# A change to a kernel

A Trainium2 kernel in Tile. Each change is traced through the code before it is run; then its result is given, and at the end why.

## The inputs

From the reference program:

~~~python
D_MODEL = 2048
BATCH = 1
SEQ = 256
DEPTH = 1
DEC_BATCH = 1
DEC_SEQ = 512
PAST_LEN = 128
H_A = 8
DK_A = 128
DV_A = 128
W_A = H_A * DV_A
CONV_DIM = 2 * H_A * DK_A + H_A * DV_A
KCONV = 5
CHUNK = 64
H_B = 8
Q_LORA = 1536
KV_LORA = 512
D_NOPE = 128
D_ROPE = 64
DV_B = 128
W_B = H_B * DV_B
Q_BLOCK = 128
ROPE_THETA = 10000.0
EPS = 1e-6
IN_SPLITS = (CONV_DIM, W_A, H_A, H_A, H_A, H_A, Q_LORA, KV_LORA, D_ROPE, W_B, D_MODEL, D_MODEL)
N_IN = sum(IN_SPLITS)
kernel_name = 'hybrid_gdn_mla_gated_encoder'
_drawn_inputs = setup_inputs
def setup_inputs(seed: int = 0) -> dict:
    key = jax.random.key(seed)
    ks = jax.random.split(key, 24)
    nrm = lambda k, shape, fan: jax.random.normal(k, shape, jnp.float32) * (fan ** -0.5)
    gain = lambda k, shape: 1.0 + 0.02 * jax.random.normal(k, shape, jnp.float32)
    def dt_bias(k):
        dt = jnp.exp(jax.random.uniform(k, (DEPTH, H_A), jnp.float32) * (math.log(0.1) - math.log(0.001)) + math.log(0.001))
        return dt + jnp.log(-jnp.expm1(-dt))
    def a_log(k):
        return jnp.log(jax.random.uniform(k, (DEPTH, H_A), jnp.float32, 1.0, 16.0))
    return {
        'x_prompt': jax.random.normal(ks[0], (BATCH, SEQ, D_MODEL), jnp.float32),
        'x_sample': jax.random.normal(ks[1], (DEC_BATCH, DEC_SEQ, D_MODEL), jnp.float32),
        'norm_in': gain(ks[2], (DEPTH, D_MODEL)),
        'w_in': nrm(ks[3], (DEPTH, D_MODEL, N_IN), D_MODEL),
        'conv_w': nrm(ks[4], (DEPTH, KCONV, CONV_DIM), KCONV),
        'a_log_f': a_log(ks[5]),
        'dt_bias_f': dt_bias(ks[6]),
        'a_log_b': a_log(ks[7]),
        'dt_bias_b': dt_bias(ks[8]),
        'o_norm_a': gain(ks[9], (DEPTH, DV_A)),
        'q_a_norm': gain(ks[10], (DEPTH, Q_LORA)),
        'w_q_b': nrm(ks[11], (DEPTH, Q_LORA, H_B * (D_NOPE + D_ROPE)), Q_LORA),
        'kv_a_norm': gain(ks[12], (DEPTH, KV_LORA)),
        'w_kv_b': nrm(ks[13], (DEPTH, KV_LORA, H_B * (D_NOPE + DV_B)), KV_LORA),
        'w_pa': nrm(ks[14], (DEPTH, W_A, D_MODEL), W_A),
        'w_pb': nrm(ks[15], (DEPTH, W_B, D_MODEL), W_B),
        'w_out': nrm(ks[16], (DEPTH, D_MODEL, D_MODEL), D_MODEL),
        'norm_f': gain(ks[17], (D_MODEL,)),
    }
def setup_inputs(seed=0):
    import zlib
    import numpy as np
    out = dict(_drawn_inputs(seed))
    spreads = {}
    factors = {'norm_in': 5.514, 'o_norm_a': 28.193, 'q_a_norm': 8.0, 'kv_a_norm': 8.0, 'norm_f': 7.974}
    for name, (base, spread) in spreads.items():
        noise = np.random.default_rng([zlib.crc32(name.encode()), seed]).standard_normal(out[name].shape)
        drawn = base * np.exp(spread * noise) if base else spread * noise
        out[name] = __import__('jax').numpy.asarray(drawn.astype(out[name].dtype))
    for name, factor in factors.items():
        out[name] = (out[name] * factor).astype(out[name].dtype)
    return out
~~~

## The kernel

This version passes the check below. Parts that the changes do not touch are left out, as marked.

~~~python
from contextlib import ExitStack
import numpy as np
import concourse.bass as bass
import concourse.tile as tile
from concourse import mybir
F32 = mybir.dt.float32
F32R = mybir.dt.float32r
AF = mybir.ActivationFunctionType
ALU = mybir.AluOpType
AX = mybir.AxisListType
PSUM = bass.MemoryType.PSUM
DRAM = bass.MemoryType.DRAM
P = 128
T = 768
NS = 512
D = 2048
KT = D // P
H = 8
NCH = T // P
SEQS = ((0, 1, 2, 3), (4, 5))
EPS = 1e-6
HALVES = ((0, 512), (512, 256))
HT = T // 2
CW = 512
WAIT = 2300.0
STEP = 3000.0
PACE = 46000.0
# ... lines 28 to 41 stand in the diff
        self.tc, self.nc, self.a = tc, tc.nc, a
        self.es = ExitStack()
        self.lo_turn = 0
        self.clock = 0.0
        self.tasks = []
        self.count = 0
        self.last_pe = None
        self.heads_on = False
        self.nosync = mybir.DependencyInfo(mybir.DependencyClass.NoSync, mybir.DependencyReason.DATA)
    def pin(self, ins, cost):
        if self.last_pe is not None:
# ... lines 53 to 58 stand in the diff
        self.pin(ins, 2.5 + (max(n, 2 * m) if rhs.dtype == F32R else 4 * max(n, m)) / 2.4)
    def tr(self, out, in_, identity):
        self.pin(self.nc.tensor.transpose(out, in_, identity), 110)
    def spawn(self, gen, wait=0.0):
        self.count += 1
        self.tasks.append((self.clock + wait, self.count, gen))
    def step_tasks(self, force=False):
# ... lines 66 to 73 left out
        try:
            w = next(t[2])
            self.tasks.append((self.clock + w, t[1], t[2]))
# ... lines 77 to 79 left out
    def run(self, main):
        for want in main:
            while self.step_tasks():
# ... lines 83 to 86 left out
    def pool(self, name, bufs=1, space=None, es=None, side=None):
        kw = {k: v for k, v in (("space", space), ("side", side)) if v is not None}
        if space is None:
            kw["reuse_waits"] = "tile"
        return (es or self.es).enter_context(self.tc.tile_pool(name=name, bufs=bufs, **kw))
    def apsum(self):
        return self.aux.tile([P, 512], F32, name="aps", tag="a")
    def evt(self):
        return self.ev.tile([P, T], F32, name="evt", tag="ev", bufs=3)
    def setup(self):
# ... lines 97 to 101 left out
        self.gin, self.gq, self.gkv, self.ona = cols[:, 0:16], cols[:, 16:28], cols[:, 28:32], cols[:, 32:33]
        self.convw = cols[:, 33:153].rearrange("p (t k) -> p t k", k=5)
        self.nf = cols[:, 153:169]
        self.ngin = c.tile([P, KT], F32, name="ngin")
# ... lines 106 to 112 left out
        self.lat_d = self.dram.tile([16, P, T], F32, name="lat_d")
# ... lines 114 to 134 left out
    def weights7(self, src):
        nc = self.nc
        raw = self.wp.tile([P, CW], F32, name="wraw", tag="wraw", bufs=3)
        nc.sync.dma_start(raw, src)
        raw = raw.rearrange("p (b c) -> p b c", b=4)
        out = []
        hi, lo = (self.wp.tile([P, CW], F32R, name=n, tag=n, bufs=3).rearrange("p (b c) -> p b c", b=4) for n in ("whi", "wlo"))
        nc.scalar.copy(hi[:, 1:], raw[:, 1:])
        nc.vector.tensor_tensor(lo[:, 1:], raw[:, 1:], hi[:, 1:].bitcast(F32), op=ALU.subtract)
        thi, tlo = (self.wq.tile([P, 4, P], F32R, name=n, bufs=2) for n in ("Thi", "Tlo"))
        t = self.scratch()
        tt = lambda o, x, y: nc.vector.tensor_tensor(o, x, y, op=ALU.subtract)
        tt(t[:, 1], raw[:, 0], raw[:, 1])
        tt(t[:, 2], raw[:, 3], raw[:, 0])
        tt(t[:, 0], raw[:, 3], t[:, 1])
        tt(t[:, 3], raw[:, 2], t[:, 0])
        nc.scalar.copy(thi, t)
        nc.gpsimd.tensor_tensor(tlo, t, thi.bitcast(F32), op=ALU.subtract)
        return (hi, lo), (thi, tlo)
    def seven(self, done, ahead):
        nc = self.nc
        n = len(self.sx)
        ps = [self.seven_ps.tile([P, 512], F32, name=f"P{i}")[:, :HT] for i in range(7)]
        for j in range(n):
            ahead()
            w = self.w7.pop(0)
            for p, (g, b, x) in zip(ps, self.SEVEN):
                hi, lo = w[g]
                xh, xl = self.sx[j][x]
                for i, (wt, xt) in enumerate(((hi, xh), (lo, xh), (hi, xl))):
                    self.mm(p, wt[:, b], xt, start=(j == 0 and i == 0), stop=(j == n - 1 and i == 2))
                    yield
            if j in self.after:
                self.after[j]()
        f = [self.feature() for _ in range(2)]
        f11, f21, f12, f22 = f[0][:, :HT], f[0][:, HT:T], f[1][:, :HT], f[1][:, HT:T]
        add = lambda eng, out, a, b: eng.tensor_tensor(out, a, b, op=ALU.add)
        s15 = self.pair()
        s1, s5 = s15[:, 0], s15[:, 1]
        nc.scalar.copy(s1, ps[0])
        add(nc.vector, f11, ps[1], s1)
        add(nc.vector, f12, ps[2], s1)
        add(nc.vector, f22, ps[3], f12)
        nc.scalar.copy(s5, ps[4])
        add(nc.vector, f21, ps[5], f22)
        add(nc.vector, f12, ps[6], f12)
        add(nc.gpsimd, f22, f22, s5)
        add(nc.gpsimd, f12, f12, s5)
        def finish():
            yield 4000
            for i in range(2):
# ... lines 186 to 191 stand in the diff
        for j in range(n):
            xa, xb = (sp.tile([P, T], F32, name=s, bufs=2) for s in ("xa", "xb"))
# ... lines 194 to 224 stand in the diff
        nc.vector.reciprocal(r, r)
        yield 24000
        for c0, m in ((0, 4), (4, 2)):
            bp = self.aux1.tile([P, 512], F32, name="bp")
            for n in range(c0, c0 + m):
                self.mm(bp[:, (n - c0) * P:(n - c0 + 1) * P], r[:, n:n + 1].broadcast_to([P, P]), self.ident, start=True, stop=True)
# ... lines 231 to 234 left out
        cv = self.pool("cv", es=self.ses)
        self.pad = cv.tile([P, 776], F32, name="pad")
        nc.gpsimd.memset(self.pad, 0.0)
    def phase0(self, pairs):
        nc, a = self.nc, self.a
        n = KT // 2
        self.wp = self.pool("wp")
        self.xa = self.pool("xa", es=self.xes, side="right")
        es = ExitStack()
        sp = self.pool("sx", es=es, side="right")
        two = lambda pool, sh, name: tuple(pool.tile(sh, F32R, name=name + x) for x in "hl")
        A = [two(self.xa, [P, HT], f"A{j}") for j in range(n)]
        B = [two(self.xa, [P, 2, HT], f"B{j}") for j in range(n)]
        S = {j: two(self.xa if j < 2 else sp, [P, 4, HT], f"S{j}") for j in list(range(2)) + list(reversed(range(2, n)))}
        self.sxt = [(A[j], B[j], S[j]) for j in range(n)]
        self.sx = []
        for j in range(n):
            d = {"A11": A[j], "A12": tuple(t[:, 0] for t in B[j]), "A22": tuple(t[:, 1] for t in B[j])}
            d.update({s: tuple(t[:, i] for t in S[j]) for i, s in enumerate(("S1", "S2", "S4", "S3"))})
            self.sx.append(d)
        self.wq = self.pool("wq", es=es)
        self.scratch = lambda: self.wq.tile([P, 4, P], F32, name="T", bufs=2)
        self.seven_ps = self.pool("p7", 1, PSUM, es)
        self.aux1 = self.pool("aux1", 1, PSUM, es)
        self.w7 = []
        steps = iter([(i, j) for i, _ in pairs for j in range(n)])
# ... lines 261 to 270 stand in the diff
                prepare()
        def ahead():
            prepare()
            if next(combos, 1) is not None:
                self.startup_done()
        def opened():
            self.startup_done = lambda: None
            ses.close()
# ... lines 279 to 282 left out
            self.sq = self.pool("sq", es=es)
            self.pair = lambda: self.sq.tile([P, 2, HT], F32, name="s15")
            self.feature = lambda: self.sq.tile([P, 776], F32, name="f", bufs=3)
            self.acc = self.sq.tile([P, T], F32, name="acc")
            self.vcol, self.qcol = (self.const.tile([P, NCH], F32, name=n) for n in ("vcol", "qcol"))
            self.one = self.const.tile([P, 1], F32, name="one")
            nc.gpsimd.memset(self.one, 1.0)
# ... lines 290 to 295 stand in the diff
        for i, done in pairs:
# ... lines 297 to 303 stand in the diff
        self.work_pools()
        self.setup2()
        self.xs = []
        for k in range(KT):
            j = k % n
            t1, t2 = (A[j], self.C[j]) if k < n else tuple(tuple(t[:, i] for t in B[j]) for i in range(2))
            self.xs.append([(0, HT) + t1, (512, HT) + t2])
    def rest_of_x(self, k0, S):
        for k in (k0, k0 + 1):
            raw = self.pad[:, 388 * (k % 2):388 * (k % 2) + HT]
            self.nc.sync.dma_start(raw, self.a["xT"][k][:, HT:])
            hi, lo = (t[:, k % 4] for t in S[k // 4])
            self.halves(hi, lo, raw, self.gin[:, k:k + 1])
            self.C.append((hi, lo))
    def first_weights(self):
        m = 4 * 96
        self.w0 = [self.weights(self.a["w0"][:, c * m:(c + 1) * m], m) for c in range(2)]
    def weights(self, src, n=CW, eng=None):
        nc = self.nc
        raw = self.wp.tile([P, CW], F32, name="wraw", tag="wraw", bufs=3)
        nc.sync.dma_start(raw[:, :n], src)
        hi = self.wp.tile([P, CW], F32R, name="whi", tag="whi", bufs=3)
        lo = self.wp.tile([P, CW], F32R, name="wlo", tag="wlo", bufs=3)
        nc.scalar.copy(hi[:, :n], raw[:, :n])
        if eng is None:
            eng = nc.gpsimd if self.lo_turn % 3 or self.heads_on else nc.vector
# ... lines 330 to 332 left out
    def project(self, src, nkt, xs, m=P, chunks=None):
        ps = self.main.tile([P, 1024], F32, name="ps", tag="ps")
        per = CW // P
        for c0 in range(0, nkt, per):
            hi, lo = chunks[c0 // per] if chunks and c0 // per < len(chunks) else self.weights(src[:, c0 * m:(c0 + per) * m], per * m)
# ... lines 338 to 348 left out
    def halves(self, dst_h, dst_l, src, g=None, eng=None):
        nc = self.nc
        if g is None:
            nc.scalar.copy(dst_h, src)
            (eng or nc.vector).tensor_tensor(dst_l, src, dst_h.bitcast(F32), op=ALU.subtract)
        else:
            nc.scalar.activation(dst_h, src, AF.Copy, scale=g)
            nc.vector.scalar_tensor_tensor(dst_l, src, g, dst_h.bitcast(F32), op0=ALU.mult, op1=ALU.subtract)
    def three(self, ps, lhs, rhs, ls, rs, start, stop):
        for i, (l, r) in enumerate(((0, 0), (0, 1), (1, 0))):
            self.mm(ps, lhs[l][ls], rhs[r][rs], start=(start and i == 0), stop=(stop and i == 2))
    def parts(self, t):
        return [(o, n, t[0][:, o:o + n], t[1][:, o:o + n]) for o, n in HALVES]
    def rows(self, col, out):
# ... lines 363 to 376 left out
    def gates(self, ps):
# ... lines 378 to 401 left out
        nc.vector.tensor_tensor(u, u, d, op=ALU.subtract)
        nc.vector.scalar_tensor_tensor(av, av, 0.0, u, op0=ALU.max, op1=ALU.add)
# ... lines 404 to 407 left out
        nc.vector.tensor_tensor(self.glo, gcol, self.ghi.bitcast(F32), op=ALU.subtract)
# ... lines 409 to 411 left out
        for i, m in enumerate((self.mUI, self.mLI, self.SL, self.SU, self.ones, self.ones)):
            o = (i % 2) * 8
            self.mm(cv[:, i], m, gcol[:, :, o:o + 8], start=True, stop=True)
# ... lines 415 to 417 left out
    def conv(self, ct, f):
        nc, pad, w = self.nc, self.pad, self.convw
        for t, n in ((0, NS), (NS, T - NS)):
            c = t + 2 + 4 * (t >= NS)
            nc.vector.tensor_tensor(pad[:, c:c + n], f[:, t:t + n], self.rstd[:, t:t + n], op=ALU.mult)
        yield 2000
# ... lines 424 to 430 stand in the diff
        nc.sync.dma_start(self.qkv_d[ct][:, NS:T], f[:, NS + 4:T + 4])
    def gdn_setup(self):
        nc, gp = self.nc, self.gp
        self.X = [gp.tile([P, NCH, P], F32, name=f"X{d}") for d in range(2)]
# ... lines 435 to 438 left out
    def gdn(self):
        nc, gp, heads, last = self.nc, self.gp, self.heads, -PACE
        for h in range(H):
            heads.append(dict(h=h, prev=heads[-1] if h else None, merged=0, left=4))
        self.spawn(self.gdn_ahead())
        for h, s in enumerate(heads):
            while h > 1 and not heads[h - 2].get("chained"):
                yield 500
            kq = s["kq"] = gp.tile([P, 2, T], F32, name="kq", bufs=2)
            for i, t in enumerate((8 + h, h)):
                nc.sync.dma_start(kq[:, i, :], self.qkv_d[t])
            yield 4000
            while not s.get("decayed") or self.clock < last + PACE or (h and not heads[h - 1].get("placed")):
                yield 500
            last = self.clock
            yield from self.gdn_front(s)
# ... lines 455 to 462 left out
    def gdn_inverse(self, s):
        gp = self.gp
        R = yield from self.gdn_blocks(s)
# ... lines 466 to 482 left out
    def gdn_decays(self, s):
        nc, gp, h = self.nc, self.gp, s["h"]
        E = s["E"] = gp.tile([P, 2, NCH, P], F32, name="E", bufs=3)
        for d in range(2):
            mask = self.minc[d].unsqueeze(1).broadcast_to([P, 3, P])
            for g0 in (0, 3):
                parts = []
# ... lines 490 to 508 left out
        for c0, n, ps in self.tposed(kT):
# ... lines 510 to 540 left out
        for c0, n, ps in self.tposed(s["kq"][:, 1, :]):
# ... lines 542 to 553 left out
        for c0, n, ps in self.tposed(vT):
            nc.vector.tensor_tensor(vs[:, c0:c0 + n, :], ps, sk[:, 0, c0:c0 + n].unsqueeze(2).broadcast_to([P, n, P]), op=ALU.mult)
        s["valued"] = True
    def gdn_blocks(self, s):
        nc, gp = self.nc, self.gp
        U, X, W, V = s["U"], self.X, self.W, self.V
# ... lines 560 to 563 left out
        rows = [slice(32 * b, 32 * b + 32) for b in range(4)]
# ... lines 565 to 583 left out
    def gdn_place(self, s, R):
        nc, X, W = self.nc, self.X, self.W
        cols = [R[:, :, 0:24].rearrange("p a (g d n) -> p d n a g", g=2, d=2)[:, d] for d in range(2)]
        for b in range(4):
            r = slice(32 * b, 32 * b + 32)
            o = 32 * (b % 2)
            dst = [X[1][r, :, r]] + [W[0][r, :, o:o + 32]] * (b < 3)
            for d, t in zip((1, 0), dst):
                nc.scalar.copy(t.rearrange("p n (a g) -> p n a g", g=2), cols[d][r])
            dst = [X[0][r, :, r]] + [W[1][r, :, o:o + 32]] * (b > 0)
            for d, t in zip((0, 1), dst):
                nc.vector.transpose(t, cols[d][r])
    def gdn_merge(self, s, d):
        nc, gp, U, X, W = self.nc, self.gp, s["U"][:, d], self.X[d], self.W[d]
        src = lambda p: slice(64 * p + 32 * d, 64 * p + 32 * d + 32)
        dst = lambda p: slice(64 * p + 32 * (1 - d), 64 * p + 32 * (1 - d) + 32)
        wc = slice(32 * d, 32 * d + 32)
        q1 = self.apsum()
        qs = s["q1s"]
        for p in range(2):
            A, B = src(p), dst(p)
            for n in range(NCH):
                self.mm(q1[B, 32 * n:32 * n + 32], U[A, n, B], W[A, n, wc], start=True, stop=True, tile_position=(A.start, B.start))
        for p in range(2):
            B = dst(p)
# ... lines 609 to 611 left out
        for p in range(2):
            A, B = src(p), dst(p)
# ... lines 614 to 617 left out
        for p in range(2):
            A, B = src(p), dst(p)
# ... lines 620 to 623 left out
        A, B = slice(64 * d, 64 * d + 64), slice(64 * (1 - d), 64 * (1 - d) + 64)
# ... lines 625 to 639 left out
    def gdn_chain(self, s, q, d):
        nc, gp, h, o = self.nc, self.gp, s["h"], s["E"][:, d]
        chunks = SEQS[q] if d == 0 else SEQS[q][::-1]
        S = None
        for step, n in enumerate(chunks):
            first, last = step == 0, step == len(chunks) - 1
# ... lines 646 to 669 left out
            if not last:
# ... lines 671 to 675 left out
                S = new
# ... lines 677 to 685 left out
    def gdn_end(self, s):
# ... lines 687 to 693 left out
        for n in range(NCH):
            nc.scalar.activation(junk, o[0][:, n, :], AF.Square, scale=rq[:, n:n + 1], accum_out=so[:, n:n + 1])
        nc.scalar.activation(so, so, AF.Sqrt, bias=self.eps, scale=1.0 / P)
        f = gp.tile([P, NCH], F32, name="f", bufs=2)
# ... lines 698 to 703 left out
        oa = self.evt()
        for c0, n, ps in self.tposed(o[0].rearrange("p n c -> p (n c)")):
            w = slice(c0 * P, (c0 + n) * P)
            nc.vector.scalar_tensor_tensor(oa[:, w], ps.rearrange("p n c -> p (n c)"), self.ona, sga[:, w], op0=ALU.mult, op1=ALU.mult)
        nc.sync.dma_start(self.oa_d[s["h"]], oa)
    def done(self, t):
        nc = self.nc
        first, dst, func = next(x for x in ((72, self.smb_d, AF.Sigmoid), (56, self.sma_d, AF.Sigmoid), (48, self.sgb_d, AF.Silu),
                                            (32, self.lat_d, None), (24, self.sga_d, AF.Silu), (0, None, None)) if t >= x[0])
        def plain(f):
            f = f[:, :T]
            if func is not None:
                nc.vector.tensor_tensor(f, f, self.rstd, op=ALU.mult)
                nc.scalar.activation(f, f, func)
            nc.sync.dma_start(dst[t - first], f)
# ... lines 719 to 725 stand in the diff
                nc.gpsimd.tensor_tensor(acc, acc, f, op=ALU.add)
            if t in (43, 47):
                yield 12000
                while not self.rooted:
                    yield 1000
# ... lines 731 to 736 stand in the diff
        raws = []
        for i in list(ids) + [None] * 2:
            if i is not None:
                t = self.evt()
                nc.sync.dma_start(t, self.lat_d[i])
                raws.append((i, t))
            if i is None or len(raws) > 2:
                i, t = raws.pop(0)
                hi, lo = place(i)
                self.halves(hi, lo, t, gain[:, i - ids[0]:i - ids[0] + 1])
                self.lat[i] = (hi, lo)
            yield 3500 if i < 12 else 0
    def park(self, i):
        return self.lp.tile([P, T], F32R, name=f"L{i}", tag=f"L{i}")
    def phase1(self):
# ... lines 752 to 755 left out
        yield from self.phase0([(i, (self.done(t), self.done(t + 1))) for i, t in enumerate(PAIRS)])
        self.ges = ExitStack()
        self.gt = self.pool("gt", es=self.ges)
        ps = yield from self.project(a["w0"], KT, self.xs, 96, chunks=self.w0)
# ... lines 760 to 783 left out
    def phase2(self):
# ... lines 785 to 788 left out
        self.lat = {}
        self.kvn = self.qn = self.kdone = False
        drams = lambda name, n, sh: [self.dram.tile(sh, F32, name=f"{name}{i}") for i in range(n)]
        self.kn_d, self.qn_d = drams("kn_d", H, [P, T]), drams("qn_d", H, [P, T])
        self.v_d, self.qr_d = drams("v_d", H, [P, NCH, P]), drams("qr_d", 4, [P, T])
# ... lines 794 to 798 left out
        def q():
            yield from self.latents(range(12), self.gq, lambda i: tuple(cp.tile([P, T], F32R, name=f"c{x}{i}") for x in "hl"))
# ... lines 801 to 818 left out
        for j in range(4):
            acc = [self.main.tile([P, 1024], F32, name="ps", tag="ps"), self.apsum()]
# ... lines 821 to 844 left out
        for j in range(4):
            ps = yield from self.project(a["w_qr"][j], 12, xs)
            raw = self.evt()
# ... lines 848 to 850 left out
        for h in range(H):
            ps = yield from self.project(a["w_qn"][h], 12, xs)
            out(ps, self.rstd, self.qn_d[h])
            if h == 3:
                self.spawn(self.early())
            if h == 6:
                yield lambda: len(self.heads) == H and all(s.get("done") for s in self.heads)
# ... lines 858 to 864 left out
    def load(self, to, i, src, place, name):
        raw = self.evt()
        self.nc.sync.dma_start(raw, src)
        if place is None:
            t = tuple(self.ap.tile([P, T], F32R, name=name + x) for x in "hl")
        else:
            t = (self.park(place), self.park(place + 1))
        self.halves(t[0], t[1], raw, eng=self.nc.gpsimd)
        to[i] = t
    def early(self):
        self.ob_d = self.dram.tile([H, P, T], F32, name="ob_d")
        self.q, self.k, self.qpe = {}, {}, {}
        for to, i, src, place, name in ((self.k, -1, self.kr_d, 0, "kpe"), (self.q, 0, self.qn_d[0], 2, "qn"),
                                        (self.k, 0, self.kn_d[0], 4, "kn"), (self.qpe, 0, self.qr_d[0], 6, "qpe")):
            self.load(to, i, src, place, name)
            yield 4000
    def attention(self):
        nc, a = self.nc, self.a
        ap = self.ap
        sc = float(192) ** -0.5
        q, k, v, qpe, ob = self.q, self.k, {}, self.qpe, {}
        kpe = k[-1]
        def loads(h):
            self.load(q, h, self.qn_d[h], 2 if h % 2 == 0 else None, "qn")
            yield 3000
            self.load(k, h, self.kn_d[h], 4 if h % 2 == 0 else None, "kn")
            yield 3000
            if h % 2 == 0:
                self.load(qpe, h // 2, self.qr_d[h // 2], 6 if h % 4 == 0 else None, "qpe")
        def two(name, sh, bufs):
            return tuple(ap.tile(sh, F32R, name=name + x, bufs=bufs) for x in "hl")
        units = [(h, t0, n, b0) for h in range(H) for t0, n, b0 in ((0, 512, 0), (0, 512, 2), (512, 256, 0))]
        full = slice(0, P)
        def scores(u):
            h, t0, n, b0 = u["u"]
            rows, keys = slice(64 * (h % 2), 64 * (h % 2) + 64), slice(t0, t0 + n)
            u["pr"] = []
            for i in range(2):
                qs = slice(t0 + (b0 + i) * P, t0 + (b0 + i + 1) * P)
                s = self.apsum()[:, :n]
                self.three(s, q[h], k[h], (full, qs), (full, keys), True, False)
                self.three(s, qpe[h // 2], kpe, (rows, qs), (rows, keys), False, True)
                m = ap.tile([P, 1], F32, name="m", bufs=4)
                nc.vector.reduce_max(m, s, axis=AX.X)
                nc.vector.tensor_scalar(m, m, -sc, None, op0=ALU.mult)
                pr = ap.tile([P, 512], F32, name="pr", bufs=6)
                z = ap.tile([P, 1], F32, name="z", bufs=4)
                nc.scalar.activation(pr[:, :n], s, AF.Exp, bias=m, scale=sc, accum_out=z)
                nc.vector.reciprocal(z, z)
# ... lines 914 to 917 left out
                u["pr"].append(pr)
                yield PAUSE
        def transposes(u):
            h, t0, n, b0 = u["u"]
            u["p"] = two("pt", [P, 4, 256], 2)
            for i, pr in enumerate(u["pr"]):
# ... lines 924 to 926 left out
                hi, lo = (t[:, :n // P, i * P:(i + 1) * P] for t in u["p"])
                self.halves(hi, lo, pt[:, :n].rearrange("p (c q) -> p c q", q=P))
                yield PAUSE
        def product(u):
            h, t0, n, b0 = u["u"]
            po = self.apsum()
            for c in range(n // P):
                for i, (l, r) in enumerate(((0, 0), (0, 1), (1, 0))):
                    self.mm(po[:, :256], v[h][l][:, t0 // P + c, :], u["p"][r][:, c, :], start=(c == 0 and i == 0), stop=(c == n // P - 1 and i == 2))
            w = slice(t0 + b0 * P, t0 + b0 * P + 256)
            nc.vector.tensor_tensor(ob[h][:, w], po[:, :256], ob[h][:, w], op=ALU.mult)
            if t0:
                nc.sync.dma_start(self.ob_d[h], ob.pop(h))
            yield PAUSE
        us = [dict(u=u) for u in units]
        for t in range(len(us) + 3):
            if t < len(us):
                h = t // 3
                if t % 3 == 0 and h + 1 < H:
                    self.spawn(loads(h + 1))
                if t % 3 == 1:
                    raw = ap.tile([P, NCH, P], F32, name="rawv")
                    nc.sync.dma_start(raw, self.v_d[h])
                    v[h] = two("v", [P, NCH, P], 2)
                    self.halves(v[h][0], v[h][1], raw, eng=nc.gpsimd)
                    ob[h] = ap.tile([P, T], F32, name="ob", bufs=2)
                    nc.sync.dma_start(ob[h], self.sgb_d[h])
                while not (h in q and h in k and h // 2 in qpe):
                    yield 300
                yield from scores(us[t])
            if 0 <= t - 2 < len(us):
                yield from transposes(us[t - 2])
            if t > 2:
                yield from product(us[t - 3])
        self.aes.close()
        self.les2.close()
        self.attended = True
    def load_halves(self, src, es, name, side=None):
        pool = self.pool(name, es=es, side=side)
        out = []
        for h in range(H):
            raw = self.evt()
            self.nc.sync.dma_start(raw, src[h])
            hi = pool.tile([P, T], F32R, name=f"{name}h{h}")
            lo = pool.tile([P, T], F32R, name=f"{name}l{h}")
            self.halves(hi, lo, raw)
            out.append(self.parts((hi, lo)))
        return out
    def phase3(self):
# ... lines 976 to 978 left out
        self.ap = self.pool("ap", es=self.aes, side="right")
        self.attended = False
        self.spawn(self.attention())
        tp = self.pool("tp", es=self.oes)
        for f in range(16):
            g = tp.tile([P, T], F32, name="g", bufs=2)
            nc.sync.dma_start(g, self.sma_d[f])
            ps = yield from self.project(a["w_pa"][f], 8, self.oa)
            nc.vector.tensor_tensor(g, ps[:, :T], g, op=ALU.mult)
            nc.sync.dma_start(pa_d[f], g)
            if f == LAST:
                yield lambda: self.attended
                op = self.pool("ob", es=bes, side="right")
                ob = [self.operands(op, h) for h in range(4)]
                tp2 = self.pool("tp2", es=tes, side="right")
                def heads():
                    yield 6000
# ... lines 996 to 1003 stand in the diff
                prepare = self.preparer([(a["w_pb7"][j], i) for j in range(8) for i in range(4)])
                prepare()
                prepare()
        self.oes.close()
        self.pes.close()
        ses = ExitStack()
        self.seven_ps = self.pool("p7", 1, PSUM, ses)
        self.feature = self.evt
        self.pair = lambda: tp2.tile([P, 2, HT], F32, name="s15")
        self.after = {}
        self.sx = [self.places(*t) for t in ob]
        mx = self.pool("mx")
        m, raws, sx = [None] * 8, [], [None] * 8
        m_d = self.dram.tile([8, P, HT], F32, name="m_d")
        def mixed(j, i, g, pa):
            def done(f):
                x = raws[j][i]
                nc.vector.tensor_tensor(g, f, g, op=ALU.mult)
                nc.vector.tensor_tensor(x, g, pa, op=ALU.add)
                if i == 0:
                    nc.sync.dma_start(m_d[j], x[:, HT:])
                elif j < 2:
                    yield 2000
                    yield from here(j)
                return
                yield
            return done
        def here(j):
            h = j - 2
            lo = [mx.tile([P, T], F32R, name=f"mX{i}{j}", tag=f"R{i}{j - 1}") for i in range(2)]
            if j < 2:
                hi = [mx.tile([P, T], F32R, name=f"mH{i}{j}") for i in range(2)]
            else:
                hi = [op.tile([P, T], F32R, name=f"mH{i}{j}", tag=f"X{i}{h}" if h < 4 else f"H{i}{h - 4}") for i in range(2)]
            m[j] = lo, hi, (mx if j < 2 else op if h < 4 else np_).tile([P, 2, 3, HT], F32R, name=f"mS{j}", tag=f"S{h}")
            sx[j] = self.places(*m[j])
            return self.combine(raws[j], *m[j])
        for j in range(8):
            raws.append([mx.tile([P, T], F32, name=f"R{i}{j}") if j < 7 else op.tile([P, T], F32, name=f"R{i}7", tag=f"H{i}2") for i in range(2)])
            tiles = [tp2.tile([P, T], F32, name=n, bufs=2) for n in ("g", "pa") * 2]
            srcs = [d[f] for f in (j, j + 8) for d in (self.smb_d, pa_d)]
            loads = iter(zip(tiles, srcs))
            def ahead(n=iter(range(4))):
                prepare()
                for _ in range((0, 1, 1, 2)[next(n)]):
                    nc.sync.dma_start(*next(loads))
            if j == 7:
                self.after = {h: (lambda h=h: self.spawn(here(h + 2))) for h in range(2)}
            yield from self.seven([mixed(j, i, *tiles[2 * i:2 * i + 2]) for i in range(2)], ahead)
        prepare = self.preparer([(a["w_out7"][j], i) for j in range(7) for i in range(8)])
        prepare()
        prepare()
        while self.tasks:
            self.step_tasks(True)
        tes.close()
        np_ = self.pool("np", es=tes, side="right")
        turn = iter(range(99))
        self.scratch = lambda: op.tile([P, 4, P], F32, name="T", tag=f"H{next(turn) % 2}3")
        self.after = {h: (lambda p=p: self.spawn(here(p))) for h, p in ((0, 5), (2, 6), (4, 7))}
        self.spawn(here(4))
        y_d = self.dram.tile([14, P, T], F32, name="y_d")
        acc = self.rstd
        self.pair = lambda: np_.tile([P, 2, HT], F32, name="s15")
        def added(f, xs):
            def done(t):
# ... lines 1069 to 1081 left out
        def last_weights(c, hi, lo):
            raw = self.wp.tile([P, CW], F32, name="wraw", tag="wraw", bufs=3)
# ... lines 1084 to 1098 left out
        for j in range(7):
            xs = []
            def ahead(n=iter(range(8))):
                prepare()
                for i in [next(n) - 6]:
                    if i >= 0:
                        xs.append(op.tile([P, T], F32, name=f"x{i}", tag=f"H{i}2"))
                        nc.sync.dma_start(xs[i], a["xT"][2 * j + i])
# ... lines 1107 to 1126 left out
        def rest_of_m():
            rs = []
            for j in range(10):
                if j < 8:
                    raw = self.evt()[:, :HT]
# ... lines 1132 to 1138 left out
        halves = [(m[k % 8][1][k // 8], m[k % 8][0][k // 8]) for k in range(KT)]
        def end(n, ps, y):
            w = slice(n * P, n * P + P)
            sp = bank()[:, 0:1]
# ... lines 1143 to 1153 left out
            for i, (f, k, t) in enumerate(yT):
                eng = nc.gpsimd if i > 2 else nc.vector
# ... lines 1156 to 1159 left out
        for n in range(NCH):
# ... lines 1161 to 1164 left out
            for k in range(KT):
                self.three(ps, halves[k], ws[k // 2], (full, w), (full, slice((k % 2) * 256, (k % 2) * 256 + 256)), k == 0, k == KT - 1)
                yield
            self.spawn(end(n, ps, y), 2600 if n < 1 else 300)
        while self.tasks:
# ... lines 1170 to 1172 left out
    def preparer(self, steps):
        steps = iter(steps)
        def prepare():
            for src, i in [next(steps, (None, 0))]:
                if src is not None:
                    self.w7.append(self.weights7(src[:, i * CW:(i + 1) * CW]))
        return prepare
    def operands(self, pool, j):
        X, Hi = ([pool.tile([P, T], F32R, name=f"{n}{i}{j}") for i in range(2)] for n in "XH")
        return X, Hi, pool.tile([P, 2, 3, HT], F32R, name=f"S{j}")
    def places(self, X, Hi, S):
        two = lambda i, o: (Hi[i][:, o:o + HT], X[i][:, o:o + HT])
        d = {"A11": two(0, 0), "S3": two(0, HT), "A12": two(1, 0), "A22": two(1, HT)}
        d.update({n: (S[:, 0, i], S[:, 1, i]) for i, n in enumerate(("S1", "S2", "S4"))})
        return d
    def combine(self, raw, X, Hi, S):
        nc = self.nc
# ... lines 1190 to 1210 stand in the diff
        yield from self.phase2()
        yield from self.phase3()
    def emit(self):
        with self.es:
# ... lines 1215 to 1227 left out
def host(inp):
    g = {k: np.asarray(v) for k, v in inp.items()}
    x = np.concatenate([g["x_sample"][0], g["x_prompt"][0]], axis=0)
    a = {"x": x, "xT": np.ascontiguousarray(x.T).reshape(KT, P, T)}
# ... lines 1232 to 1281 left out
~~~

## The check

Each version is built for the chip and then run in the instruction-level simulator with its race detector on. The run must end, and the outputs must be finite and agree with the reference within bounds. A version can fail by a data race, a semaphore race, a deadlock, NaN or inf, wrong values, a read of memory that it has not written, or a refusal by the build. The simulator fills memory that was never written with NaN and refuses most reads of bytes that still belong to an earlier tile. Tile gives a tile its slot at its first write; tiles of one tag take their slots in the order in which the code first writes them, while other ready work may be reordered; a deadlock over slots is found when the kernel is built.

## Change 1, to the kernel above

~~~diff
--- before.py
+++ after.py
@@ -28,14 +28,14 @@
 PAUSE = 1000.0
 LAST = 12
 OTHERS = range(80, 88)
+FIRST = 6
 def order():
     conv, lat = list(range(0, 24, 2)), list(range(32, 48, 2))
     silu, rest = [24, 26, 28, 30, 48, 50, 52, 54], list(range(56, OTHERS[0], 2))
-    out = lat[:3]
-    lat = lat[3:] + silu
+    out, between = lat[:FIRST], lat[FIRST:] + silu + rest
     for c in conv:
-        out += [c, lat.pop(0)]
-    return out + lat + rest
+        out += [c, between.pop(0)]
+    return out + between
 PAIRS = order()
 class Layer:
     def __init__(self, tc, a):
@@ -53,6 +53,8 @@
             pass
         self.last_pe = ins.ins.name
         self.clock += cost
+    def here_on(self, ins):
+        self.tc.add_manual_dep(ins.ins, self.last_pe, self.nosync, reason="order")
     def mm(self, out, lhsT, rhs, start, stop, **kw):
         ins = self.nc.tensor.matmul(out, lhsT, rhs, start=start, stop=stop, **kw)
         n, m = rhs.free_size(), lhsT.free_size()
@@ -186,6 +188,25 @@
                 yield from done[i](f[i])
                 yield 1000
         self.spawn(finish())
+    def ordinary(self, done, ahead):
+        nc = self.nc
+        n = KT // 2
+        ps = [self.seven_ps.tile([P, 512], F32, name=f"P{i}")[:, :HT] for i in range(4)]
+        for j in range(n):
+            ahead()
+            w = [t.rearrange("p (b c) -> p b c", b=4) for t in self.w7.pop(0)]
+            A, B, S = self.sxt[j]
+            for k, parts in enumerate(((A, [t[:, 3] for t in S]), tuple([t[:, i] for t in B] for i in range(2)))):
+                for t, x in enumerate(parts):
+                    for f, b in enumerate(((1, 0), (2, 3))[k]):
+                        for i, (l, r) in enumerate(((0, 0), (1, 0), (0, 1))):
+                            self.mm(ps[2 * f + t], w[l][:, b], x[r], start=(j == k == i == 0), stop=(j == n - 1 and k == 1 and i == 2))
+                        yield
+        for i in range(2):
+            f = self.sp.tile([P, T], F32, name="xb", bufs=2)
+            nc.scalar.copy(f[:, :HT], ps[2 * i])
+            nc.vector.tensor_copy(f[:, HT:], ps[2 * i + 1])
+            done[i](f)
     def combos(self, sp):
         nc, a = self.nc, self.a
         n = KT // 2
@@ -194,31 +215,46 @@
             ga, gb = self.gin[:, j:j + 1], self.gin[:, j + n:j + n + 1]
             nc.sync.dma_start(xa, a["xT"][j])
             nc.sync.dma_start(xb, a["xT"][j + n])
-            S = [sp.tile([P, HT], F32, name=f"S{i}") for i in range(3)]
+            St = sp.tile([P, 2, HT], F32, name="St", bufs=2)
             a11, a21, a12, a22 = xa[:, :HT], xa[:, HT:], xb[:, :HT], xb[:, HT:]
             A, B, Sj = self.sxt[j]
             stt = lambda o, x, g, y, op: nc.vector.scalar_tensor_tensor(o, x, g, y, op0=ALU.mult, op1=op)
             self.halves(A[0], A[1], a11, ga)
+            self.halves(Sj[0][:, 3], Sj[1][:, 3], a21, ga)
             nc.scalar.activation(xb, xb, AF.Copy, scale=gb)
-            stt(S[0], a21, ga, a22, ALU.add)
-            nc.gpsimd.tensor_tensor(a21, a11, a21, op=ALU.subtract)
-            stt(S[1], a11, self.ngin[:, j:j + 1], S[0], ALU.add)
             self.halves(B[0], B[1], xb.rearrange("p (b c) -> p b c", b=2))
-            nc.vector.tensor_tensor(S[2], a12, S[1], op=ALU.subtract)
-            self.halves(Sj[0][:, 1], Sj[1][:, 1], S[1], eng=nc.gpsimd)
-            self.halves(Sj[0][:, 3], Sj[1][:, 3], a21, ga)
-            self.halves(Sj[0][:, 0], Sj[1][:, 0], S[0], eng=nc.gpsimd)
-            self.halves(Sj[0][:, 2], Sj[1][:, 2], S[2], eng=nc.gpsimd)
+            stt(St[:, 0], a21, ga, a22, ALU.add)
+            stt(St[:, 1], a11, self.ngin[:, j:j + 1], St[:, 0], ALU.add)
+            self.halves(Sj[0][:, :2], Sj[1][:, :2], St, eng=nc.gpsimd)
+            nc.vector.tensor_tensor(a12, a12, St[:, 1], op=ALU.subtract)
+            self.halves(Sj[0][:, 2], Sj[1][:, 2], a12)
             yield
+        for j in range(n):
+            xa = sp.tile([P, T], F32, name="xa", bufs=2)
+            nc.sync.dma_start(xa, a["xT"][j])
+            nc.gpsimd.tensor_tensor(xa[:, HT:], xa[:, :HT], xa[:, HT:], op=ALU.subtract)
+            hi, lo = (t[:, 3] for t in self.sxt[j][2])
+            self.halves(hi, lo, xa[:, HT:], self.gin[:, j:j + 1])
+            yield
+    def first_squares(self):
+        for i in range(2):
+            f = self.feature()[:, :T]
+            self.nc.sync.dma_start(f, self.lat_d[i])
+            yield 4000
+            if i:
+                self.nc.scalar.activation(f, f, AF.Square)
+                self.nc.gpsimd.tensor_tensor(self.acc, self.acc, f, op=ALU.add)
+            else:
+                self.nc.scalar.activation(self.acc, f, AF.Square)
     def sums(self):
         nc, a = self.nc, self.a
         r2 = self.tq.tile([P, NCH, 4], F32, name="rcol2")
         for n in range(NCH):
             for i in range(4):
                 xt = self.tq.tile([P, 512], F32, name="xtok", bufs=2)
-                nc.sync.dma_start(xt, a["x"][n * P:(n + 1) * P, i * 512:(i + 1) * 512])
+                self.here_on(nc.sync.dma_start(xt, a["x"][n * P:(n + 1) * P, i * 512:(i + 1) * 512]))
                 nc.scalar.activation(xt, xt, AF.Square, accum_out=r2[:, n, i:i + 1])
-                yield 2000
+                yield 3300
         r = self.rcol
         nc.vector.reduce_sum(r, r2, axis=AX.X)
         nc.scalar.activation(r, r, AF.Sqrt, bias=self.eps, scale=1.0 / D)
@@ -261,10 +297,11 @@
         def prepare():
             for i, j in [next(steps, (None, None))]:
                 if i is not None:
-                    self.w7.append(self.weights7(a["w_in7"][i][:, j * CW:(j + 1) * CW]))
+                    self.w7.append((self.weights7 if i else self.weights)(a["w_in7"][i][:, j * CW:(j + 1) * CW]))
         prepare()
         ses = ExitStack()
-        combos = self.combos(self.pool("sp", es=ses))
+        self.sp = self.pool("sp", es=ses)
+        combos = self.combos(self.sp)
         for k in range(2):
             next(combos)
             if k == 0:
@@ -290,6 +327,7 @@
             self.rooted = False
             self.tes, self.ses = ExitStack(), es
             self.tq = self.pool("tq", es=self.tes)
+            self.spawn(self.first_squares())
             self.spawn(self.sums(), 3000)
         self.startup_done = opened
         self.after = {}
@@ -297,7 +335,7 @@
             if i == pairs[-1][0]:
                 self.after = {j: (lambda j=j: self.rest_of_x(2 * j - 4, S)) for j in range(2, 6)}
                 self.after[6] = lambda: self.first_weights()
-            yield from self.seven(done, ahead)
+            yield from (self.seven if i else self.ordinary)(done, ahead)
         while self.tasks:
             self.step_tasks(True)
         es.close()
@@ -424,7 +462,7 @@
         acc = f[:, :772]
         nc.vector.tensor_scalar(acc, pad[:, 0:772], w[:, ct, 0:1], None, op0=ALU.mult)
         for k in range(1, 5):
-            yield 1500
+            yield 3200
             nc.vector.scalar_tensor_tensor(acc, pad[:, k:k + 772], w[:, ct, k:k + 1], acc, op0=ALU.mult, op1=ALU.add)
         nc.scalar.activation(acc, acc, AF.Silu)
         nc.sync.dma_start(self.qkv_d[ct][:, 0:NS], f[:, 0:NS])
@@ -719,7 +757,7 @@
             if dst is not self.lat_d:
                 return
             acc = self.acc
-            if t in (32, 44):
+            if t == 44:
                 nc.scalar.activation(acc, f, AF.Square)
             else:
                 nc.scalar.activation(f, f, AF.Square)
@@ -731,6 +769,8 @@
                 ps = self.aux1.tile([P, 512], F32, name="bp")
                 self.latent_norm(ps, acc, *((1536, self.qcol) if t == 43 else (512, self.vcol)))
                 yield 3000
+        if t - PAIRS[0] in (0, 1):
+            return lambda f: nc.sync.dma_start(dst[t - first], f)
         return (lambda f: self.conv(t, f)) if dst is None else plain
     def latents(self, ids, gain, place):
         nc = self.nc
@@ -996,8 +1036,8 @@
                     for h, t in enumerate(ob):
                         raw = [tp2.tile([P, T], F32, name=n, bufs=2) for n in ("g", "pa")]
                         for i in range(2):
-                            nc.sync.dma_start(raw[i], self.ob_d[h + 4 * i])
-                        yield 1500
+                            self.here_on(nc.sync.dma_start(raw[i], self.ob_d[h + 4 * i]))
+                        yield 3200
                         yield from self.combine(raw, *t)
                 self.spawn(heads())
                 self.scratch = lambda: tp2.tile([P, 4, P], F32, name="T", bufs=2)
@@ -1190,21 +1230,22 @@
         xa, xb = raw
         t = self.evt().rearrange("p (b c) -> p b c", b=2)
         a11, a21, a12, a22 = xa[:, :HT], xa[:, HT:], xb[:, :HT], xb[:, HT:]
-        tt = lambda eng, o, x, y, op=ALU.subtract: eng.tensor_tensor(o, x, y, op=op)
+        tt = lambda eng, o, x, y, op=ALU.subtract: self.here_on(eng.tensor_tensor(o, x, y, op=op))
+        copy = lambda o, x: self.here_on(nc.scalar.copy(o, x))
         tt(nc.vector, t[:, 0], a21, a22, ALU.add)
         tt(nc.vector, t[:, 1], t[:, 0], a11)
-        nc.scalar.copy(Hi[1], xb)
+        copy(Hi[1], xb)
         tt(nc.gpsimd, a21, a11, a21)
-        yield 1500
-        nc.scalar.copy(S[:, 0, :2], t)
+        yield 3200
+        copy(S[:, 0, :2], t)
         tt(nc.gpsimd, X[1], xb, Hi[1].bitcast(F32))
-        yield 1500
+        yield 3200
         tt(nc.vector, S[:, 1, :2], t, S[:, 0, :2].bitcast(F32))
-        nc.scalar.copy(Hi[0], xa)
+        copy(Hi[0], xa)
         tt(nc.vector, a12, a12, t[:, 1])
-        yield 1500
+        yield 3200
         tt(nc.vector, X[0], xa, Hi[0].bitcast(F32))
-        nc.scalar.copy(S[:, 0, 2], a12)
+        copy(S[:, 0, 2], a12)
         tt(nc.vector, S[:, 1, 2], a12, S[:, 0, 2].bitcast(F32))
     def whole(self):
         yield from self.phase1()
~~~

### Trace

1. The hunks in order.
- `order()`: six latent pairs go first, then conv pairs alternate with the rest.
- `here_on`: a NoSync edge to `last_pe`.
- `ordinary`: a plain product for pass 0, using PSUM tags P0 to P3 and sp tag "xb".
- `combos`: sp tile `St`, and a second loop that rewrites S part 3.
- `first_squares`: reloads lat_d[0] and lat_d[1] into `acc`.
- `sums`: the yield goes from 2000 to 3300.
- `prepare`, `self.sp`, the spawn and the dispatch on `i`.
- `conv`: 1500 to 3200.
- `done`: the Square reset stays only for t == 44, and a direct store serves the first pair.
- `heads`: 1500 to 3200.
- `combine`: three yields of 1500 become 3200, and its operations are wrapped in `here_on`.

2. Order. `out` is 32, 34, ..., 42. `between` has 2 + 8 + 12 = 22 entries and 12 conv pairs pop 12 of them, giving 6 + 24 + 10 = 40 passes. The old order gave 3 + 24 + 1 + 12 = 40. No pop meets an empty list.

3. Does `ordinary` compute the same product? From `weights7`, raw[1], raw[0], raw[2], raw[3] are B11, B12, B21, B22. With k = 0 the code takes `(1, 0)[f]` against A11 and S part 3. With k = 1 it takes `(2, 3)[f]` against a12 and a22. Part 3 holds ga*a21 through `self.halves(Sj[0][:, 3], Sj[1][:, 3], a21, ga)`. Each of the four banks gets start only at j = k = i = 0 and stop at j = 7, k = 1, i = 2. The bank tiles are separate, so one group's start clears no other group's bits, as the Trainium skill's PSUM page describes for the zero region. The tail copies have one PSUM input each, on ScalarE and VectorE, into SBUF.

4. Is part 3 right at each reader? Two `next(combos)` calls come first, and each `ahead` adds one. At ordinary j `combos` has made 3 + j entries, enough for j. The second loop's trip 0 is yield 9, at ordinary j = 6, after ordinary j = 0 was read. At pass 1, trip j, yield 11 + j is done, while that trip needs yield 9 + j. At j = 6 the generator ends and `opened` runs, before pass 1's end calls `feature()`. The "xb" tiles in `ordinary` come while `sp` is open. This closes.

5. The `combos` arithmetic. S1 = ga*a21 + a22, S2 = S1 - ga*a11, S4 = a12 - S2. B's halves are taken from `xb` before a12 is overwritten. Indices 0, 1, 2 match `self.sx`. The GpSimd operands are all SBUF.

6. Is `acc` initialised before 34 adds to it? One seven-pass of n = 8 costs 168 × (2.5 + 384/2.4) = 168 × 162.5 = 27300. `opened` comes 6825 before pass 1's end. `first_squares` writes `acc` at +4000 and adds at about +8000, while 34's add comes at +6825 + 4000. Good. The 43 norm comes at about +133000, while 44's Square follows pass 7, at about +174600. `sums` ends its timed part at 3000 + 24 × 3300 + 24000 = 106200, and the first conv (pass 6) starts at about +147300. `rstd` is in time, as far as the unprinted tail of `sums` allows.

7. Conv slots. A conv pair's finish takes 4000 + 14800 + 1000 + 14800 = 34600, more than a pass. At the next end, 27300, only f[1] is held. Three "f" slots leave two for the next pair, and conv pairs are never adjacent. No slot cycle.

8. `here_on`. Every edge goes to a PE instruction already traced, so the edges point backwards. It removes no semaphore. `last_pe` is set long before the first use.

9. `combine` is a task released by the clock, while its reader, `seven`, waits for nothing. Do all writes still come before the reads? `heads` is spawned at f == `LAST` = 12. Three projections follow (13, 14, 15). Each has 8 k-tiles × 3 × (215.8 + 109.2) = 7800, so 23400 in all. The printed lines then close pools and enter `seven`, with no forced task drain and no `yield lambda`. Here n = 4, so trip j starts at 23400 + 3412j: 23400, 26812, 30225, 33637.

10. The old schedule: `yield 6000`, then per head 1500 + 3 × 1500 = 6000. Heads end at 12000, 18000, 24000 and 30000, each before its trip. The new one: per head 3200 + 9600 = 12800, so 18800, 31600, 44400 and 57200. Head 0 is in time. Head 1 ends at 31600 against a reader at 26812, head 2 at 44400 against 30225, and head 3 at 57200 against 33637.

11. What is missing at trip 1? Head 1's `combine` starts at 22000 and steps at 25200 and 28400, with the last part at 31600. At 26812 `Hi[1]`, t, `S[:, 0, :2]` and `X[1]` are traced. `Hi[0]`, `X[0]`, `S[:, 1, :2]` and `S[:, :, 2]` are not. `places` gives A11 as `(Hi[0], X[0])`, and all seven products of trip 1 end by 30225, before `X[0]`. So a matmul that reads `X[0]` of ob[1] is traced ahead of `tt(nc.vector, X[0], xa, ...)`. At trip 3 (33637) head 3's combine has not begun at all; its DMA is first issued at 44400. Dependency tracking only orders against writers already traced, so nothing holds the matmul back.

12. Could rounding or other tasks save it? Steps only happen at or after their time, so rounding adds delay. From the spawn to these trips the clock moves only in `pin`, and `yield lambda: self.attended` comes before the spawn, so attention adds no later PE time. The gap is 4800 at trip 1 and 23500 at trip 3, more than the unprinted `project` lines plausibly hide.

13. A second place agrees. `after` spawns here(7) after trip 4, at 17062. Three yields end it near 26975, while trip 7 starts at 23887. With 1500 it ended near 22100. Here(6) ends near 20150 against 20475, barely in time. The slower pace breaks here(7) as well.

14. Weighing. The new first pass, the combinations and the `acc` order hold. The certain fault met first is the phase 3 read of ob[1]'s operands before they are written, fixed in trace order on every schedule. Those bytes are unwritten or an earlier tile's, so a refused read is expected. A complaint at build time is the lesser alternative.

Verdict before the run: it reads memory that it has not written, or goes out of bounds (chance of passing: 10 in 100).

### Result

The version read memory that it had not written, or went out of bounds.

~~~text
RuntimeError: Attempt to read data for sbuf tensor H01_23160 (id: 3547) accessed memory that's potentially conflicting with
  - vl_22788 (line 935, 
~~~

## Trying a fix

Steps 9 to 11 found this fault. `H01_23160` is ob[1]'s `Hi[0]`, written last-but-one step of `combine`; attention's `vl_22788` (line 935) still conflicts there. The message is cut afterwards. A repair must finish all heads and here(7) before their trips, so four yields need 1500.

~~~diff
--- before.py
+++ after.py
@@ -1038,5 +1038,5 @@
                         for i in range(2):
                             self.here_on(nc.sync.dma_start(raw[i], self.ob_d[h + 4 * i]))
-                        yield 3200
+                        yield 1500
                         yield from self.combine(raw, *t)
                 self.spawn(heads())
@@ -1237,12 +1237,12 @@
         copy(Hi[1], xb)
         tt(nc.gpsimd, a21, a11, a21)
-        yield 3200
+        yield 1500
         copy(S[:, 0, :2], t)
         tt(nc.gpsimd, X[1], xb, Hi[1].bitcast(F32))
-        yield 3200
+        yield 1500
         tt(nc.vector, S[:, 1, :2], t, S[:, 0, :2].bitcast(F32))
         copy(Hi[0], xa)
         tt(nc.vector, a12, a12, t[:, 1])
-        yield 3200
+        yield 1500
         tt(nc.vector, X[0], xa, Hi[0].bitcast(F32))
         copy(S[:, 0, 2], a12)
~~~

By the waits alone the heads end again near 12000, 18000, 24000 and 30000, before readers at 23400 to 33637, and here(7) ends near 22100 before 23887. The `here_on` edges stay and point backwards, and no space or slot count changes. The first pass, `sums` and `conv` keep their new form. What remains is a wrong value or a late fault that the refused read hid; the traced algebra makes that unlikely. Chance of passing: 86 in 100.

The patched version passed the check.

The run confirms that 1500 in these four waits brings the writes ahead of their readers; no chip ran the patched version. It cures the fault by clock margin and gives up the slower pace there. "so four yields need 1500" is too strong. `seven` still lacks a guard, a place to mend. No run tried here(7) at 3200 with the heads in time, so the fault forecast for it was not tested.

## Why change 1 failed

The rule comes from the code and the Tile facts: dependencies follow trace order, so a matmul traced before the copy that fills its operand finds no writer to depend on. In the kernel before the change the 1500 waits protected these lines: every head ended before its trip.

A chip would be harmed too (not run): no semaphore orders the matmul behind the copy, so it multiplies stale data.

The trace in hindsight. The forecast was right, by the right cause. Steps 9 to 11 decided it, and they hold. The refused tile is one that step 11 lists as untraced at 26812, though its closing example was `X[0]`. The result settles the doubt of step 12 about the unprinted `project` lines, at least for head 1. Step 13, here(7) near 26975 against 23887, was not reached by the failing run, and it rests on left-out lines for `self.sx`. In the patched version here(7) ends near 22100. Step 6 left the tail of `sums` open; the patched version passed with it.

To carry over. When waits in a clock-paced task are lengthened, add up the waits from the task's start to the last write of each item, those of earlier items included, and compare the sum with the emission clock of each consumer that has no guard.
